# Expert-weight prefetch deepened from six to seven experts by borrowing X and MIX, with token dispatch by gather for pairs 2 to 15

A Trainium2 kernel in raw Bass, reviewed for correctness before it was run.

## The reference

~~~python
import jax, jax.numpy as jnp
from jax import lax
import numpy as np
D_MODEL = 1024
BATCH = 1
SEQ = 512
DEPTH = 1
D_MIX = D_MODEL
EPS = 1e-6
GLA_HEADS = 4
GLA_DK = D_MODEL // 32
GLA_DV = D_MODEL // 16
GLA_QK = GLA_HEADS * GLA_DK
GLA_W = GLA_HEADS * GLA_DV
GLA_RANK = 16
GLA_TAU = 16.0
GLA_CHUNK = 64
FNET_GROUPS = 4
FNET_DG = D_MODEL // 16
FNET_W = FNET_GROUPS * FNET_DG
MLA_HEADS = 8
MLA_NOPE = D_MODEL // 16
MLA_ROPE = D_MODEL // 32
MLA_V = D_MODEL // 16
MLA_Q_RANK = D_MODEL // 4
MLA_KV_RANK = D_MODEL // 8
MLA_W = MLA_HEADS * MLA_V
ROPE_THETA = 10000.0
Q_BLOCK = 128
IN_SPLITS = (GLA_QK, GLA_QK, GLA_W, GLA_W, GLA_RANK, GLA_RANK, FNET_W, MLA_Q_RANK, MLA_KV_RANK, MLA_ROPE)
IN_WIDTH = GLA_QK * 2 + GLA_W * 2 + GLA_RANK * 2 + FNET_W + MLA_Q_RANK + MLA_KV_RANK + MLA_ROPE
N_GROUPS = 4
EXPERTS_PER_GROUP = 8
N_EXPERTS = N_GROUPS * EXPERTS_PER_GROUP
TOP_K = 2
D_EXPERT = D_MODEL // 4
kernel_name = "hybrid_gla_fnet_mla_hmoe_encoder"
def rms_norm(x, g):
    xf = x.astype(jnp.float32)
    y = xf * lax.rsqrt(jnp.mean(xf * xf, axis=-1, keepdims=True) + EPS)
    return (y * g.astype(jnp.float32)).astype(x.dtype)
def rope_tables(positions):
    inv = 1.0 / (ROPE_THETA ** (jnp.arange(0, MLA_ROPE, 2, dtype=jnp.float32) / MLA_ROPE))
    ang = positions.astype(jnp.float32)[..., None] * inv
    return jnp.cos(ang), jnp.sin(ang)
def apply_rope(x, cos, sin):
    x1, x2 = jnp.split(x.astype(jnp.float32), 2, axis=-1)
    return jnp.concatenate([x1 * cos - x2 * sin, x1 * sin + x2 * cos], axis=-1).astype(x.dtype)
def gla_direction(q, k, v, log_a, inclusive):
    B, S, H, dk = q.shape
    dv = v.shape[-1]
    C = GLA_CHUNK
    N = S // C
    f32 = jnp.float32
    qc = q.astype(f32).reshape(B, N, C, H, dk)
    kc = k.astype(f32).reshape(B, N, C, H, dk)
    vc = v.astype(f32).reshape(B, N, C, H, dv)
    b = jnp.cumsum(log_a.reshape(B, N, C, H, dk), axis=2)
    b_last = b[:, :, -1]
    q_dec = qc * jnp.exp(b)
    k_inv = kc * jnp.exp(-b)
    k_end = kc * jnp.exp(b_last[:, :, None] - b)
    mask = jnp.tril(jnp.ones((C, C), dtype=bool), 0 if inclusive else -1)
    att = jnp.where(mask, jnp.einsum('bnihd,bnjhd->bnhij', q_dec, k_inv), 0.0)
    o_intra = jnp.einsum('bnhij,bnjhv->bnihv', att, vc)
    kv = jnp.einsum('bnjhd,bnjhv->nbhdv', k_end, vc)
    decay = jnp.exp(b_last).transpose(1, 0, 2, 3)
    def step(state, inp):
        kv_n, dec_n = inp
        return dec_n[..., None] * state + kv_n, state
    _, s_prev = lax.scan(step, jnp.zeros((B, H, dk, dv), f32), (kv, decay))
    o_inter = jnp.einsum('bnihd,nbhdv->bnihv', q_dec, s_prev)
    return (o_intra + o_inter).reshape(B, S, H, dv)
def gla_mixer(q, k, v, g, a_f, a_b, wa_f, ba_f, wa_b, ba_b, norm_g):
    B, S, _ = q.shape
    qh = q.reshape(B, S, GLA_HEADS, GLA_DK) * (GLA_DK ** -0.5)
    kh = k.reshape(B, S, GLA_HEADS, GLA_DK)
    vh = v.reshape(B, S, GLA_HEADS, GLA_DV)
    log_af = (jax.nn.log_sigmoid((a_f @ wa_f + ba_f).astype(jnp.float32)) / GLA_TAU).reshape(B, S, GLA_HEADS, GLA_DK)
    log_ab = (jax.nn.log_sigmoid((a_b @ wa_b + ba_b).astype(jnp.float32)) / GLA_TAU).reshape(B, S, GLA_HEADS, GLA_DK)
    o_f = gla_direction(qh, kh, vh, log_af, True)
    o_b = jnp.flip(gla_direction(jnp.flip(qh, 1), jnp.flip(kh, 1), jnp.flip(vh, 1), jnp.flip(log_ab, 1), False), 1)
    o = rms_norm(o_f + o_b, norm_g).reshape(B, S, GLA_W)
    return (o * jax.nn.silu(g.astype(jnp.float32))).astype(q.dtype)
def fnet_mixer(u, w_mix):
    B, S, _ = u.shape
    uf = u.astype(jnp.float32).reshape(B, S, FNET_GROUPS, FNET_DG)
    f = jnp.fft.fft2(uf, axes=(1, 3), norm='ortho').real
    y = jnp.einsum('bsgc,gcd->bsgd', f, w_mix.astype(jnp.float32))
    return y.reshape(B, S, FNET_W).astype(u.dtype)
def mla_mixer(c_q, c_kv, k_r, cos, sin, q_norm_g, w_uq, kv_norm_g, w_ukv):
    B, S, _ = c_q.shape
    q = (rms_norm(c_q, q_norm_g) @ w_uq).reshape(B, S, MLA_HEADS, MLA_NOPE + MLA_ROPE)
    q_nope = q[..., :MLA_NOPE]
    q_rope = apply_rope(q[..., MLA_NOPE:], cos[:, :, None], sin[:, :, None])
    kv = (rms_norm(c_kv, kv_norm_g) @ w_ukv).reshape(B, S, MLA_HEADS, MLA_NOPE + MLA_V)
    k_nope = kv[..., :MLA_NOPE]
    v = kv[..., MLA_NOPE:]
    k_rope = apply_rope(k_r, cos, sin)
    scale = (MLA_NOPE + MLA_ROPE) ** -0.5
    nb = S // Q_BLOCK
    qn_blocks = q_nope.reshape(B, nb, Q_BLOCK, MLA_HEADS, MLA_NOPE).transpose(1, 0, 2, 3, 4)
    qr_blocks = q_rope.reshape(B, nb, Q_BLOCK, MLA_HEADS, MLA_ROPE).transpose(1, 0, 2, 3, 4)
    def attend(blk):
        qn, qr = blk
        s = (jnp.einsum('bqhd,bkhd->bhqk', qn, k_nope, preferred_element_type=jnp.float32)
             + jnp.einsum('bqhr,bkr->bhqk', qr, k_rope, preferred_element_type=jnp.float32)) * scale
        p = jax.nn.softmax(s, axis=-1)
        return jnp.einsum('bhqk,bkhv->bqhv', p.astype(v.dtype), v)
    o = lax.map(attend, (qn_blocks, qr_blocks))
    return o.transpose(1, 0, 2, 3, 4).reshape(B, S, MLA_W)
def hier_moe(h, w_rg, b_rg, w_re, b_re, w_gate, w_up, w_down):
    B, S, D = h.shape
    t = h.reshape(B * S, D)
    f32 = jnp.float32
    grp_p = jax.nn.softmax((t @ w_rg + b_rg).astype(f32), axis=-1)
    grp_w, grp_idx = lax.top_k(grp_p, 1)
    exp_logits = (t @ w_re + b_re).astype(f32).reshape(-1, N_GROUPS, EXPERTS_PER_GROUP)
    in_grp = jnp.einsum('tg,tge->te', jax.nn.one_hot(grp_idx[:, 0], N_GROUPS, dtype=f32), exp_logits)
    e_w, e_idx = lax.top_k(jax.nn.softmax(in_grp, axis=-1), TOP_K)
    e_w = e_w / jnp.sum(e_w, axis=-1, keepdims=True)
    expert_id = grp_idx * EXPERTS_PER_GROUP + e_idx
    combine = jnp.sum(jax.nn.one_hot(expert_id, N_EXPERTS, dtype=f32) * (grp_w * e_w)[..., None], axis=1)
    y = jnp.zeros(t.shape, f32)
    for e in range(N_EXPERTS):
        he = jax.nn.silu(t @ w_gate[e]) * (t @ w_up[e])
        y = y + combine[:, e:e + 1] * (he @ w_down[e]).astype(f32)
    return y.reshape(B, S, D).astype(h.dtype)
def setup_inputs(seed: int = 0) -> dict:
    key = jax.random.key(seed)
    ks = jax.random.split(key, 32)
    nrm = lambda k, shape, s: jax.random.normal(k, shape, jnp.float32) * s
    gain = lambda k, shape: 1.0 + 0.02 * jax.random.normal(k, shape, jnp.float32)
    L = DEPTH
    x = jax.random.normal(ks[0], (BATCH, SEQ, D_MODEL), jnp.float32)
    positions = (jnp.arange(SEQ, dtype=jnp.int32)[None, :]
                 + jax.random.randint(ks[1], (BATCH, 1), 0, 1024, dtype=jnp.int32))
    return {
        "x": x,
        "positions": positions,
        "norm1_g": gain(ks[2], (L, D_MODEL)),
        "w_in": nrm(ks[3], (L, D_MODEL, IN_WIDTH), D_MODEL ** -0.5),
        "gla_wa_f": nrm(ks[4], (L, GLA_RANK, GLA_QK), GLA_RANK ** -0.5),
        "gla_ba_f": nrm(ks[5], (L, GLA_QK), 0.1),
        "gla_wa_b": nrm(ks[6], (L, GLA_RANK, GLA_QK), GLA_RANK ** -0.5),
        "gla_ba_b": nrm(ks[7], (L, GLA_QK), 0.1),
        "gla_norm_g": gain(ks[8], (L, GLA_DV)),
        "fnet_w": nrm(ks[9], (L, FNET_GROUPS, FNET_DG, FNET_DG), FNET_DG ** -0.5),
        "mla_q_norm_g": gain(ks[10], (L, MLA_Q_RANK)),
        "mla_w_uq": nrm(ks[11], (L, MLA_Q_RANK, MLA_HEADS * (MLA_NOPE + MLA_ROPE)), MLA_Q_RANK ** -0.5),
        "mla_kv_norm_g": gain(ks[12], (L, MLA_KV_RANK)),
        "mla_w_ukv": nrm(ks[13], (L, MLA_KV_RANK, MLA_HEADS * (MLA_NOPE + MLA_V)), MLA_KV_RANK ** -0.5),
        "w_out": nrm(ks[14], (L, D_MIX, D_MODEL), D_MIX ** -0.5),
        "norm2_g": gain(ks[15], (L, D_MODEL)),
        "moe_w_rg": nrm(ks[16], (L, D_MODEL, N_GROUPS), D_MODEL ** -0.5),
        "moe_b_rg": nrm(ks[17], (L, N_GROUPS), 0.01),
        "moe_w_re": nrm(ks[18], (L, D_MODEL, N_EXPERTS), D_MODEL ** -0.5),
        "moe_b_re": nrm(ks[19], (L, N_EXPERTS), 0.01),
        "moe_w_gate": nrm(ks[20], (L, N_EXPERTS, D_MODEL, D_EXPERT), D_MODEL ** -0.5),
        "moe_w_up": nrm(ks[21], (L, N_EXPERTS, D_MODEL, D_EXPERT), D_MODEL ** -0.5),
        "moe_w_down": nrm(ks[22], (L, N_EXPERTS, D_EXPERT, D_MODEL), D_EXPERT ** -0.5),
        "final_norm_g": gain(ks[23], (D_MODEL,)),
    }
def reference(x, positions, norm1_g, w_in, gla_wa_f, gla_ba_f, gla_wa_b, gla_ba_b, gla_norm_g, fnet_w,
              mla_q_norm_g, mla_w_uq, mla_kv_norm_g, mla_w_ukv, w_out, norm2_g, moe_w_rg, moe_b_rg,
              moe_w_re, moe_b_re, moe_w_gate, moe_w_up, moe_w_down, final_norm_g):
    cos, sin = rope_tables(positions)
    split_at = [int(i) for i in np.cumsum(IN_SPLITS)[:-1]]
    for l in range(DEPTH):
        xn = rms_norm(x, norm1_g[l])
        proj = xn @ w_in[l]
        gq, gk, gv, gg, gaf, gab, fu, cq, ckv, kr = jnp.split(proj, split_at, axis=-1)
        o_gla = gla_mixer(gq, gk, gv, gg, gaf, gab, gla_wa_f[l], gla_ba_f[l], gla_wa_b[l], gla_ba_b[l], gla_norm_g[l])
        o_fnet = fnet_mixer(fu, fnet_w[l])
        o_mla = mla_mixer(cq, ckv, kr, cos, sin, mla_q_norm_g[l], mla_w_uq[l], mla_kv_norm_g[l], mla_w_ukv[l])
        x = x + jnp.concatenate([o_gla, o_fnet, o_mla], axis=-1) @ w_out[l]
        x = x + hier_moe(rms_norm(x, norm2_g[l]), moe_w_rg[l], moe_b_rg[l], moe_w_re[l], moe_b_re[l],
                         moe_w_gate[l], moe_w_up[l], moe_w_down[l])
    return rms_norm(x, final_norm_g)
_drawn_inputs = setup_inputs
def setup_inputs(seed=0):
    import zlib
    import numpy as np
    out = dict(_drawn_inputs(seed))
    spreads = {}
    factors = {'gla_ba_b': 3.368,
     'gla_norm_g': 37.336,
     'mla_q_norm_g': 5.451,
     'mla_kv_norm_g': 8.0,
     'moe_b_rg': 52.168,
     'moe_b_re': 30.048,
     'final_norm_g': 8.45,
     'gla_wa_f': 3.16,
     'gla_ba_f': 6.002,
     'gla_wa_b': 3.155,
     'norm2_g': 8.0}
    for name, (base, spread) in spreads.items():
        noise = np.random.default_rng([zlib.crc32(name.encode()), seed]).standard_normal(out[name].shape)
        drawn = base * np.exp(spread * noise) if base else spread * noise
        out[name] = __import__('jax').numpy.asarray(drawn.astype(out[name].dtype))
    for name, factor in factors.items():
        out[name] = (out[name] * factor).astype(out[name].dtype)
    return out
~~~

## The kernel before

This version passed the check below.

Parts that the change does not touch are left out, as marked.

~~~python
from contextlib import ExitStack
import numpy as np
import concourse.bass as bass
from concourse import mybir
F32 = mybir.dt.float32
I32 = mybir.dt.int32
ALU = mybir.AluOpType
ACT = mybir.ActivationFunctionType
AX = mybir.AxisListType.X
P = 128
D = 1024
S = 512
T = S // P
C = D // P
EPS = 1e-6
GQ, GK, GV, GG, GA, FU, CQ, CKV, KR, W_IN = 0, 128, 256, 512, 768, 800, 1056, 1312, 1440, 1472
GH, GDK, GDV, TAU, CHUNK = 4, 32, 64, 16.0, 64
NCH = S // CHUNK
FREQ = S // 2 + 1
MH, NOPE, ROPE, MV = 8, 64, 32, 64
QD = NOPE + ROPE
HALF = ROPE // 2
NG, EPG, NE, DE = 4, 8, 32, 256
BLOCK = 64
RING = 4
FIRST = RING + 2
TURNS = (NE - FIRST) // RING
GATHERED = (2, 3, 4)
OVB = S // BLOCK
STACK, ONE_UP, SMALL = 65, 65 + NG + NE, 65 + NG + NE + BLOCK
EMPTY = 4096.0
NBIG = -1.0e30
MAGIC = 12582912.0
TWO_PI_PARTS = (6.28125, 0.0019350051879882812, 3.019916e-07, -1.9551e-11)
def psum_plan():
    plan, fills, frees = {}, [0] * 8, [0] * 8
    def use(key, bank, readers=1, fill=1):
        fills[bank] += fill
        before = frees[bank]
        frees[bank] += readers
        plan[key] = (bank, fills[bank], before, frees[bank])
    turn = [0]
    def ring(key, readers=1):
        use(key, turn[0] % 8, readers)
        turn[0] += 1
    for c in range(C):
# ... lines 47 to 107 left out
OUT_ORDER = [("out", 0, 0), ("out", 0, 1), ("out", 1, 0), ("T", 0), ("out", 1, 1), ("Lf", 0), ("out", 2, 0),
# ... lines 109 to 111 left out
def attention_order():
# ... lines 113 to 122 left out
    return steps
def picked(pair):
    return pair not in GATHERED
def picks(pair):
    return sum(picked(q) for q in range(pair + 1))
def shape_constants():
    k = np.arange(S)
# ... lines 130 to 152 left out
    rank = np.tile(np.arange(NE) - 100.0, (P, 1))
    return {"c_rank": rank.astype(f), "c_ident": np.eye(P, dtype=f), "c_dft": dft.astype(f), "c_chan": chan.astype(f),
            "c_mask": mask.astype(np.int32), "c_tri": tri.astype(f), "c_small": small.astype(f)}
def encoder_kernel(nc, d, out):
    ctx = ExitStack()
    with ctx:
        def sb(name, shape, dt=F32):
            return ctx.enter_context(nc.sbuf_tensor(name, shape, dt))
        def sem(name):
            return ctx.enter_context(nc.semaphore(name))
        PLAN, FILLS, FREES = psum_plan()
        x_v = d["x"].rearrange("b (t p) n -> p (b t) n", p=P)
        out_v = out.rearrange("b (t p) n -> p (b t) n", p=P)
        w_in_v = d["w_in"][0].rearrange("(p c) n -> p c n", c=C)
        w_out_v = d["w_out"][0].rearrange("(c p) n -> p c n", c=C)
        w_gate_v = d["moe_w_gate"][0].rearrange("e (p c) n -> e p (c n)", c=C)
        w_up_v = d["moe_w_up"][0].rearrange("e (p c) n -> e p (c n)", c=C)
        w_down_v = d["moe_w_down"][0].rearrange("e (c p) n -> e p c n", c=2)
        x2_d = nc.dram_tensor("x2_scratch", (S, D), F32, kind="Internal").ap()
        list_d = nc.dram_tensor("list_scratch", (NE * S, 1), F32, kind="Internal").ap()
        y_d = nc.dram_tensor("y_scratch", (2 * S, D), F32, kind="Internal").ap()
        x2_rows = x2_d.rearrange("t (h n) -> (t h) n", h=2)
        y_rows = y_d.rearrange("t (h n) -> (t h) n", h=2)
        X = sb("X", [P, T, D])
        MIX = sb("MIX", [P, T, D])
        XT = sb("XT", [P, C * S])
        WO = sb("WO", [P, C * D])
        EW = sb("EW", [P, RING, 3, C * DE])
        G = sb("G", [P, 5632])
        ident = sb("ident", [P, P])
        mask = sb("mask", [P, 2, P], I32)
        tri = sb("tri", [P, 2, P])
        small = sb("small", [P, SMALL])
        pos1 = sb("pos1", [P, T, NE])
        rank = sb("rank", [P, NE])
        wr = sb("wr", [P, C, 64])
        rbias = sb("rbias", [P, NG + NE])
        gain1 = sb("gain1", [P, C])
        gainq = sb("gainq", [P, 2])
        gainkv = sb("gainkv", [P, 1])
# ... lines 193 to 201 left out
        def view(region, start, shape):
            n = 1
            for s in shape:
                n *= s
            ap = region[:, start:start + n]
            if len(shape) == 1:
                return ap
            names = "abcd"[:len(shape)]
            return ap.rearrange(f"p ({' '.join(names)}) -> p {' '.join(names)}",
                                **{k: s for k, s in zip(names[1:], shape[1:])})
        xnT = view(XT, 0, (C, S))
        att = view(XT, 0, (T, GH, P))
        kend_tok = view(XT, 2048, (2, T, P))
        state = view(XT, 3072, (2, NCH, GDV))
        wof = WO[:, :]
        dft = view(WO, 0, (2, T, FREQ))
        AB = view(WO, 4096, (2, 2, S))
        gexp = view(WO, 6144, (2, 2, S))
        q_diag = view(WO, 0, (2, T, GH, P))
        state_diag = view(WO, 4096, (2, NCH, GH, GDV))
        osq = view(XT, 2048, (T, GH * GDV))
# ... lines 223 to 228 left out
        V = view(ew01, 8192, (T, MH * MV))
# ... lines 230 to 259 left out
        rs = sb("rs", [P, T * MH])
        ri = sb("ri", [P, T * MH])
        lfill = sb("lfill", [P, P])
        held = sb("held", [P, 2])
        g2b = view(G, 4608, (D,))
        sqj = view(G, 3584, (D,))
        tot = sb("tot", [P, 2, NCH])
        dec = sb("dec", [P, 2, NCH])
        xeT = view(WO, 6144, (2, C, P))
        sel = view(G, 4608, (2, T, 2, BLOCK))
        sel0 = view(G, 2560, (T, 2, BLOCK))
        Y = view(G, 2560, (2, 512))
        hs = view(G, 3584, (2, P))
        hg = view(G, 3840, (2, P))
        hT = view(G, 4096, (2, 2, BLOCK))
        gfb = view(XT, 0, (D,))
        xg = [G[:, 2048:2560], G[:, 4608:5120]]
        gu_at = [EW[:, s, 0:2].rearrange("p w n -> p (w n)") for s in range(RING)]
        gu_at += [WO[:, 0:2 * C * DE], XT[:, 0:2 * C * DE]]
        dn_at = [EW[:, s, 2] for s in range(RING)] + [WO[:, 2 * C * DE:3 * C * DE], G[:, 0:C * DE]]
        lg = view(G, 0, (T, NG + NE))
        rt = view(G, 160, (T, 14, NE))
        mska = view(G, 2048, (T, NE))
        oh = view(G, 2176, (T, 2, NE))
        lst = G[0:NE, 2432:2560]
        rn2 = view(G, 3080, (T, 8))
        lv = view(G, 4352, (3, NE))
        lf = view(G, 3120, (2, P))
        ovl = view(G, 4448, (4,))
        ov_g = sb("ov_g", [P, 1], I32)
        ov_s = sb("ov_s", [P, 1], I32)
        junk = XT
        ywide = EW[:, :].rearrange("p r w n -> p (r w n)")
        ypair = view(ywide, 0, (T, 2, D))
        banks = [ctx.enter_context(nc.psum_tensor(f"bank{b}", [P, 512], F32)) for b in range(8)]
        bank_full = [sem(f"bank_full{b}") for b in range(8)]
        bank_free = [sem(f"bank_free{b}") for b in range(8)]
        x_landed = [sem(f"x_landed{t}") for t in range(T)]
# ... lines 298 to 342 left out
        x2_ready = sem("x2_ready")
        x2_stored = sem("x2_stored")
        logit_ready = sem("logit_ready")
        rexp_ready = sem("rexp_ready")
# ... lines 347 to 355 left out
        sel_ready = sem("sel_ready")
        gu_landed = [sem(f"gu_landed{s}") for s in range(FIRST)]
        dn_landed = [sem(f"dn_landed{s}") for s in range(FIRST)]
        xe_full = sem("xe_full")
        xe_ready = sem("xe_ready")
        gu_full = sem("gu_full")
        silu_done = sem("silu_done")
        hg_ready = sem("hg_ready")
        hT_full = sem("hT_full")
        hT_ready = sem("hT_ready")
        y_full = sem("y_full")
        y_ready = sem("y_ready")
        y_stored = [sem(f"y_stored{s}") for s in range(2)]
        ov_w = sem("ov_w")
        ov_list = sem("ov_list")
        ov_idx = sem("ov_idx")
        ov_x = sem("ov_x")
        ov_xt = sem("ov_xt")
        ov_xc = sem("ov_xc")
        ov_gu = sem("ov_gu")
        ov_silu = sem("ov_silu")
        ov_hg = sem("ov_hg")
        ov_hT = sem("ov_hT")
        ov_hc = sem("ov_hc")
        ov_y = sem("ov_y")
        ov_yc = sem("ov_yc")
        ov_stored = sem("ov_stored")
        moe_done = sem("moe_done")
        pair_landed = [[sem(f"pair_landed{t}_{r}") for r in range(2)] for t in range(T)]
        root_ready = sem("root_ready")
        out_ready = sem("out_ready")
        out_stored = sem("out_stored")
        def open_bank(key):
            b, _, before, _ = PLAN[key]
            if before:
                nc.tensor.wait_ge(bank_free[b], before)
            return banks[b]
        def close_bank(ins, key):
            ins.then_inc(bank_full[PLAN[key][0]], 1)
        def filled(eng, key):
            b, full, _, _ = PLAN[key]
            eng.wait_ge(bank_full[b], full)
            return banks[b]
        def free_bank(ins, key):
            ins.then_inc(bank_free[PLAN[key][0]], 1)
        def drained(eng, key):
            b, _, _, after = PLAN[key]
            eng.wait_ge(bank_free[b], after)
# ... lines 404 to 410 left out
        N_CONSTS = 12
        block = ctx.enter_context(nc.Block())
        @block.sync
        def _(sp):
            sp.dma_start(small[:, :], d["c_small"]).then_inc(first_landed, 16)
            sp.dma_start(posi[:, :],
                         d["positions"].rearrange("b (t p) -> p (b t)", p=P),
                         allow_slow_non_contiguous=True).then_inc(first_landed, 16)
            sp.dma_start(ident[:, :], d["c_ident"]).then_inc(first_landed, 16)
            sp.dma_start(gain1[:, :], d["norm1_g"][0].rearrange("(p c) -> p c", c=C)).then_inc(first_landed, 16)
# ... lines 421 to 460 left out
            sp.dma_start(w_out_sb[:, C // 2:], w_out_v[:, C // 2:]).then_inc(wout_landed, 16)
            def load_gate_up(place, e):
                one = isinstance(e, int)
                for w, src in enumerate((w_gate_v, w_up_v)):
                    sp.dma_start(gu_at[place][:, w * C * DE:(w + 1) * C * DE],
                                 src[e] if one else src[e].rearrange("e p n -> p (e n)")).then_inc(gu_landed[place], 16)
            def load_down(place, e):
                one = isinstance(e, int)
                sp.dma_start(dn_at[place].rearrange("p (c n) -> p c n", c=2),
                             w_down_v[e] if one else w_down_v[e].rearrange("e p c n -> p (e c) n")).then_inc(dn_landed[place], 16)
            for h in range(MH):
                drained(sp, ("qT", h))
            for s in (2, 3):
                load_gate_up(s, s)
                load_down(s, s)
            for t in range(T):
                drained(sp, ("O", t))
            for s in (0, 1):
                load_gate_up(s, s)
                load_down(s, s)
            for t in range(T):
                if t == T - 1:
                    for u in range(T):
                        for n in range(2):
                            drained(sp, ("out", u, n))
                    load_gate_up(RING, RING)
                    load_down(RING, RING)
                sp.wait_ge(x2_ready, t + 1)
                sp.dma_start(x2_d[t * P:(t + 1) * P, :], MIX[:, t, :]).then_inc(x2_stored, 16)
            for t in range(T):
                drained(sp, ("Lf", t))
            load_gate_up(RING + 1, RING + 1)
            sp.wait_ge(scattered, 16 * 2 * T)
            for i in range(2):
                sp.dma_start(lst[:, i * BLOCK:(i + 1) * BLOCK],
                             list_d.rearrange("(e s) o -> e (s o)", e=NE)[:, 0:BLOCK]).then_inc(list_loaded, 16)
            sp.wait_ge(idx_ready, 1)
            load_down(RING + 1, RING + 1)
            for s in range(RING):
                sp.wait_ge(gu_full, s + 1)
                load_gate_up(s, FIRST + s)
                sp.wait_ge(y_full, s + 1)
                load_down(s, FIRST + s)
            with sp.Fori(1, TURNS) as i:
                for s in range(RING):
                    e = i * RING + (FIRST + s)
                    sp.wait_ge(gu_full, i * RING + (FIRST + s - RING + 1))
                    load_gate_up(s, bass.ds(e, 1))
                    sp.wait_ge(y_full, i * RING + (FIRST + s - RING + 1))
                    load_down(s, bass.ds(e, 1))
            for e in range(FIRST + TURNS * RING, NE):
                sp.wait_ge(gu_full, e - RING + 1)
                load_gate_up((e - FIRST) % RING, e)
                sp.wait_ge(y_full, e - RING + 1)
                load_down((e - FIRST) % RING, e)
            sp.dma_start(gfb, d["final_norm_g"].partition_broadcast(P)).then_inc(gf_landed, 16)
            sp.wait_ge(nmax_ready, 1)
            sp.wait_ge(y_full, NE)
            with sp.If(sp.value_load(nmax[0:1, 0:1]) > BLOCK):
                with sp.Fori(0, NE) as e:
                    with sp.Fori(0, OVB) as k:
                        for q in range(2):
                            sp.wait_ge(held_done, e * (OVB * 3) + k * 3 + 1)
                            sp.dma_start(ovl[q * BLOCK:(q + 1) * BLOCK, 0:1],
                                         list_d[bass.ds(e * S + k * BLOCK, BLOCK), :]).then_inc(ov_list, 16)
                        for w, src in enumerate((w_gate_v, w_up_v)):
                            sp.wait_ge(ov_y, e * OVB + k + 1)
                            sp.dma_start(EW[:, 0, w], src[bass.ds(e, 1)].rearrange("e p n -> p (e n)")).then_inc(ov_w, 16)
                        sp.dma_start(EW[:, 0, 2].rearrange("p (c n) -> p c n", c=2),
                                     w_down_v[bass.ds(e, 1)].rearrange("e p c n -> p (e c) n")).then_inc(ov_w, 16)
            sp.wait_ge(moe_done, 1)
            for t in range(T):
                for r in range(2):
# ... lines 534 to 539 left out
        def _(pe):
            pe.wait_ge(first_landed, 64)
            for t in range(T):
                pe.wait_ge(xn_ready, t + 1)
                for c in range(C):
                    if t == 0:
                        open_bank(("xT", c))
                    mm = pe.transpose(banks[PLAN[("xT", c)][0]][:, t * P:(t + 1) * P], MIX[:, t, c:D:C], ident[:, :])
                    if t == T - 1:
                        close_bank(mm, ("xT", c))
# ... lines 550 to 738 left out
            for step in OUT_ORDER:
# ... lines 740 to 768 left out
                elif kind == "pick":
# ... lines 770 to 773 left out
                    for c in range(C):
# ... lines 775 to 777 left out
                        if t == T - 1 and c % 4 == 3:
                            mm.then_inc(xe_full, 1)
                else:
                    pe.wait_ge(picks_ready, t + 1)
# ... lines 782 to 812 left out
            def down(place, par):
# ... lines 814 to 819 left out
                return mm
            def expert(e, r, pick, turns, place, loads, prev, prev_loads):
                known = isinstance(e, int)
                par = r % 2
                pe.wait_ge(gu_landed[place], loads * 32)
                pe.wait_ge(xe_ready, e + (2 - par))
                if not (known and e < 2):
                    pe.wait_ge(hg_ready, e - 1)
                gate_up(place, par, r // 2).then_inc(gu_full, 1)
                if known and e == 0:
                    pe.wait_ge(list_loaded, 32)
                    ps = open_bank("listT")
                    close_bank(pe.transpose(ps[:, 0:NE], lst, ident[0:NE, 0:NE]), "listT")
                if not (known and e >= NE - 2):
                    pe.wait_ge(xe_ready, e + 1)
                    if pick:
                        pe.wait_ge(sel_ready, turns)
                        select(par, 1 - r // 2).then_inc(xe_full, 1)
                    else:
                        pe.wait_ge(xg_landed[par], turns * 16)
                        tokens(par, par).then_inc(xe_full, 1)
                if not (known and e < 1):
                    last_down(e - 1, prev, prev_loads, 1 - par)
                pe.wait_ge(hg_ready, e + 1)
                if not (known and e < 2):
                    pe.wait_ge(hT_ready, e - 1)
                if known and e == 0:
                    drained(pe, "listT")
                transpose_h(par).then_inc(hT_full, 1)
            def last_down(e, place, loads, par):
                pe.wait_ge(dn_landed[place], loads * 16)
                pe.wait_ge(hT_ready, e + 1)
                if not (isinstance(e, int) and e < 2):
                    pe.wait_ge(y_ready, e - 1)
                down(place, par).then_inc(y_full, 1)
            def place(e):
                return (e, 1) if e < FIRST else ((e - FIRST) % RING, (e - FIRST) // RING + 2)
            def known_expert(e):
                nxt = e // 2 + 1
                expert(e, e % 4, picked(nxt), picks(nxt) + T - 1 if picked(nxt) else nxt + 1 - picks(nxt), *place(e), *place(e - 1))
            drained(pe, "count")
            for t in range(T):
                drained(pe, ("pos", t))
                drained(pe, ("L", t))
            for e in range(FIRST + RING):
                known_expert(e)
            with pe.Fori(1, TURNS) as i:
                for s in range(RING):
                    e = FIRST + s
                    expert(i * RING + e, e % 4, True, i * (RING // 2) + (picks(e // 2 + 1) + T - 1),
                           s, i + 2, (s - 1) % RING, i + (2 if s else 1))
            for e in range(FIRST + TURNS * RING, NE):
                known_expert(e)
            last_down(NE - 1, *place(NE - 1), (NE - 1) % 2)
            pe.wait_ge(nmax_ready, 1)
            pe.wait_ge(y_ready, NE)
            with pe.If(pe.value_load(nmax[0:1, 0:1]) > BLOCK):
                pe.nop().then_inc(ov_y, 1)
                with pe.Fori(0, NE * OVB) as n:
                    pe.wait_ge(ov_x, n * 16 + 16)
                    tokens(0, 0).then_inc(ov_xt, 1)
                    pe.wait_ge(ov_w, n * 48 + 48)
                    pe.wait_ge(ov_xc, n + 1)
                    gate_up(0, 0, 0).then_inc(ov_gu, 1)
                    pe.wait_ge(ov_hg, n + 1)
                    transpose_h(0).then_inc(ov_hT, 1)
                    pe.wait_ge(ov_hc, n + 1)
                    down(0, 0).then_inc(ov_y, 1)
        @block.scalar
        def _(act):
# ... lines 890 to 1010 left out
            for step in OUT_ORDER:
                kind, t = step[0:2]
                if kind == "out":
# ... lines 1014 to 1018 left out
                    if n == 1:
                        root_guess(rn2[:, t, 2:3], rn2[:, t, 1:2])
                elif kind == "T":
                    for q in range(1 if t == T - 1 else 2):
                        ps = filled(act, ("x2T", t, q))
                        free_bank(act.activation(xnT[:, 4 * q:4 * q + 4, t * P:(t + 1) * P],
                                                 ps[:, :].rearrange("p (c n) -> p c n", c=4), ACT.Copy), ("x2T", t, q))
                elif kind == "Lf":
                    ps = filled(act, step)
                    if t >= 2:
                        act.wait_ge(bank_full[PLAN[("L", t - 2)][0]], PLAN[("L", t - 2)][1])
                    free_bank(act.activation(lf[:, t % 2], ps[:, 0:P], ACT.Copy), step)
                elif kind == "pos":
                    act.wait_ge(logit_ready, 2 * t + 1)
                    act.activation(rt[:, t, 1, 0:NG], lg[:, t, 0:NG], ACT.Exp, bias=rt[:, t, 0, 3:4],
# ... lines 1034 to 1036 left out
            act.preload_act_table_set("silu_and_others")
            def expert(e, slot):
                act.wait_ge(gu_full, e + 1)
                if not (isinstance(e, int) and e < 2):
                    act.wait_ge(hg_ready, e - 1)
                act.activation(hs[:, slot % 2], banks[2 + slot % 2][:, 0:P], ACT.Silu).then_inc(silu_done, 1)
# ... lines 1043 to 1045 left out
            def copy_tokens(k, half, buf, pick):
                act.wait_ge(xe_full, k + 1)
                if pick:
                    ins = act.activation(xeT[:, buf, 4 * half:4 * half + 4],
                                         banks[half][:, :].rearrange("p (j s) -> p j s", j=4), ACT.Copy)
                else:
                    ins = copy_gathered(buf, half)
                ins.then_inc(xe_ready, 1)
            for half in range(2):
                copy_tokens(half, half, 0, True)
            def step(e, s, pick):
                expert(e, s)
                if not (isinstance(e, int) and e >= NE - 2):
                    copy_tokens(e + 2, s % 2, 1 - s // 2, pick)
            for e in range(2 * RING):
                step(e, e % RING, picked(e // 2 + 1))
            with act.Fori(2, NE // RING - 1) as i:
                for s in range(RING):
                    step(i * RING + s, s, True)
            for e in range(NE - RING, NE):
                step(e, e % RING, picked(e // 2 + 1))
            act.wait_ge(nmax_ready, 1)
            act.wait_ge(y_ready, NE)
            with act.If(act.value_load(nmax[0:1, 0:1]) > BLOCK):
                with act.Fori(0, NE * OVB) as n:
                    act.wait_ge(ov_xt, n + 1)
                    copy_gathered(0, 0).then_inc(ov_xc, 1)
                    act.wait_ge(ov_gu, n + 1)
                    act.activation(hs[:, 0], banks[2][:, 0:P], ACT.Silu).then_inc(ov_silu, 1)
            act.preload_act_table_set("natural_log_exp_and_others")
            for t in range(T):
                act.wait_ge(x3_ready, t + 1)
                act.activation(sqj, X[:, t, :], ACT.Square, accum_out=stat[:, 48 + t:49 + t]).then_inc(squares_ready, 1)
                act.wait_ge(squares_ready, SQ3 + t + 1)
                root_guess(stat[:, 56 + t:57 + t], stat[:, 52 + t:53 + t])
        @block.vector
        def _(dve):
# ... lines 1083 to 1087 left out
            def refine(guess, var, tmp, count=None):
                dve.wait_ge(guess_ready, count or norms[0])
                link(dve.tensor_tensor(tmp, guess, guess, ALU.mult))
                link(dve.scalar_tensor_tensor(tmp, tmp, -0.5, var, ALU.mult, ALU.mult))
# ... lines 1092 to 1105 left out
            for t in range(T):
                for u in ((0, 1) if t == 0 else (t + 1,) if t < T - 1 else ()):
                    dve.wait_ge(squares_ready, u + 1)
                    variance(stat[:, 4 + u:5 + u], stat[:, u:u + 1], D)
                    dve.wait_ge(var_ready, norms[0])
                refine(stat[:, 8 + t:9 + t], stat[:, 4 + t:5 + t], stat[:, 12 + t:13 + t], t + 1)
                dve.wait_ge(x_landed[t], 16)
                dve.tensor_scalar(MIX[:, t, :], X[:, t, :], stat[:, 8 + t:9 + t], None, ALU.mult).then_inc(xn_ready, 1)
            for c in range(1, C, 2):
                ps = filled(dve, ("xT", c))
# ... lines 1116 to 1237 left out
            for i in range(T * MH + 6):
                if i < T * MH:
                    ps = filled(dve, ("S", i))
                    dve.tensor_reduce(nm[:, i:i + 1], ps[:, :], AX, ALU.max, negate=True).then_inc(neg_max, 1)
                if 1 <= i <= T * MH:
                    normalise(i - 1)
# ... lines 1244 to 1253 left out
            def first_max(vals, k, t, r, onehot, m):
# ... lines 1255 to 1259 left out
                return dve.tensor_scalar(onehot, a, b, None, ALU.is_equal)
            def choose(first, buf):
                e = slice(first, first + 2) if isinstance(first, int) else bass.ds(first, 2)
                dve.tensor_tensor(sel[:, buf], pos1[:, :, e].unsqueeze(3).to_broadcast([P, T, 2, BLOCK]),
                                  small[:, ONE_UP:].unsqueeze(1).unsqueeze(1).to_broadcast([P, T, 2, BLOCK]),
                                  ALU.is_equal).then_inc(sel_ready, 1)
            for step in OUT_ORDER:
# ... lines 1267 to 1294 left out
                elif kind == "L":
# ... lines 1296 to 1299 left out
                    ohg, l32 = rt[:, t, 2, 0:NG], rt[:, t, 4]
                    dve.tensor_reduce(sc[:, 3:4], lg[:, t, 0:NG], AX, ALU.max, negate=True).then_inc(logit_ready, 1)
                    link(first_max(lg[:, t, 0:NG], NG, t, 3, ohg, sc[:, 2:3]))
                    link(dve.tensor_scalar(ohg, ohg, -NBIG, NBIG, ALU.mult, ALU.add))
# ... lines 1304 to 1331 left out
            dve.tensor_copy(nmax[:, :], lv[:, 0, 0:1]).then_inc(nmax_ready, 1)
            choose(2, 1)
            ps = filled(dve, "listT")
            dve.wait_ge(nmax_ready, 1)
# ... lines 1336 to 1341 left out
            def gated(e, slot):
                dve.wait_ge(silu_done, e + 1)
                if not (isinstance(e, int) and e < 2):
                    dve.wait_ge(hT_full, e - 1)
                dve.tensor_tensor(hg[:, slot % 2], hs[:, slot % 2], banks[2 + slot % 2][:, P:2 * P],
                                  ALU.mult).then_inc(hg_ready, 1)
            def copy_h(e, slot):
                dve.wait_ge(hT_full, e + 1)
                if not (isinstance(e, int) and e < 2):
                    dve.wait_ge(y_full, e - 1)
                dve.tensor_copy(hT[:, slot % 2].rearrange("p m s -> p (m s)"),
                                banks[6 + slot % 2][:, 0:P]).then_inc(hT_ready, 1)
            def copy_y(e, turn2, slot):
                dve.wait_ge(y_full, e + 1)
                if not (isinstance(e, int) and e < 2):
                    dve.wait_ge(y_stored[slot % 2], turn2 * 16)
                dve.tensor_copy(Y[:, slot % 2], banks[4 + slot % 2][:, :]).then_inc(y_ready, 1)
            def step(e, turn, s):
                known = isinstance(e, int)
                gated(e, s)
                if not (known and e < 1):
                    copy_y(e - 1, turn * (RING // 2) + (s - 1) // 2, (s - 1) % RING)
                copy_h(e, s)
                if s % 2 == 0 and not (known and (e + 4 >= NE or not picked(e // 2 + 2))):
                    dve.wait_ge(xe_full, e + 2)
                    choose(e + 4, s // 2)
            for e in range(2 * RING):
                step(e, e // RING, e % RING)
            with dve.Fori(2, NE // RING - 1) as i:
                for s in range(RING):
                    step(i * RING + s, i, s)
            for e in range(NE - RING, NE):
                step(e, NE // RING - 1, e % RING)
            copy_y(NE - 1, (NE - 1) // 2, RING - 1)
            dve.wait_ge(nmax_ready, 1)
            with dve.If(dve.value_load(nmax[0:1, 0:1]) > BLOCK):
                with dve.Fori(0, NE * OVB) as n:
                    dve.wait_ge(ov_list, n * 32 + 32)
                    dve.tensor_scalar(ovl[:, 1:2], ovl[:, 0:1], float(S), -2.0 * S, ALU.is_ge, ALU.mult).then_inc(ov_tmp, 1)
                    dve.tensor_scalar(ovl[:, 2:3], ovl[:, 0:1], 2.0, small[:, 40:41], ALU.mult, ALU.add).then_inc(ov_tmp, 1)
                    dve.wait_ge(ov_tmp, n * 2 + 2)
                    dve.tensor_copy(ov_s[:, :], ovl[:, 2:3]).then_inc(ov_idx, 1)
                    dve.tensor_tensor(ov_g[:, :], ovl[:, 2:3], ovl[:, 1:2], ALU.add).then_inc(ov_idx, 1)
                    dve.wait_ge(ov_silu, n + 1)
# ... lines 1386 to 1388 left out
                    dve.wait_ge(ov_y, n + 2)
                    dve.tensor_copy(Y[:, 0], banks[4][:, :]).then_inc(ov_yc, 1)
            def mean_square(t):
                dve.wait_ge(squares_ready, SQ3 + t + 1)
                variance(stat[:, 52 + t:53 + t], stat[:, 48 + t:49 + t], D)
                dve.wait_ge(var_ready, norms[0])
            def root(t):
                dve.wait_ge(guess_ready, norms[0])
                guess, tmp = stat[:, 56 + t:57 + t], stat[:, 60 + t:61 + t]
                link(dve.tensor_tensor(tmp, guess, guess, ALU.mult))
                link(dve.scalar_tensor_tensor(tmp, tmp, -0.5, stat[:, 52 + t:53 + t], ALU.mult, ALU.mult))
                dve.scalar_tensor_tensor(guess, tmp, 1.5, guess, ALU.add, ALU.mult).then_inc(root_ready, 1)
            def finish(t):
                dve.wait_ge(root_ready, t + 1)
                dve.scalar_tensor_tensor(X[:, t, :], X[:, t, :], stat[:, 56 + t:57 + t], gfb,
                                         ALU.mult, ALU.mult).then_inc(out_ready, 1)
            dve.wait_ge(gf_landed, 16)
            for t in range(T):
                dve.wait_ge(pair_landed[t][0], 16)
                link(dve.scalar_tensor_tensor(X[:, t, :], ypair[:, t, 0], wts[:, t, 0:1], X[:, t, :], ALU.mult, ALU.add))
                if t >= 1:
                    mean_square(t - 1)
                dve.wait_ge(pair_landed[t][1], 16)
                dve.scalar_tensor_tensor(X[:, t, :], ypair[:, t, 1], wts[:, t, 1:2], X[:, t, :],
                                         ALU.mult, ALU.add).then_inc(x3_ready, 1)
                if t >= 1:
                    root(t - 1)
                    finish(t - 1)
            mean_square(T - 1)
            root(T - 1)
            finish(T - 1)
        @block.gpsimd
        def _(pool):
            link = linker(pool, pool_chain)
            def hold():
                pool.tensor_tensor(held[:, 0:1], held[:, 1:2], held[:, 1:2], ALU.add).then_inc(held_done, 1)
            pool.memset(held[:, :], 0.0).then_inc(held_done, 1)
# ... lines 1426 to 1458 left out
            for i in range(4):
                drained(pool, ("AB", i))
            pool.memset(WO[:, 0:4096], 0.0).then_inc(diag_zero, 1)
            for t in range(T):
                drained(pool, ("fy", t))
            for dd in range(2):
                drained(pool, ("kendT", dd))
            pool.memset(WO[:, 4096:], 0.0).then_inc(diag_zero, 1)
            for t in range(T):
                drained(pool, ("o", t))
            pool.tensor_tensor(MIX[:, :, 0:256], MIX[:, :, 0:256], vg[:, :, 256:512], ALU.mult).then_inc(gla_out, 1)
            pool.wait_ge(list_filled, 16)
            for t in range(T):
                pool.wait_ge(dest_ready, t + 1)
                for r in range(2):
                    pool.indirect_dma_start(list_d, bass.IndirectOffsetOnAxis(ap=dest[:, t, r:r + 1], axis=0),
                                            small[:, 41 + 2 * t + r:42 + 2 * t + r], None,
                                            bounds_check=NE * S - 1, oob_is_err=False).then_inc(scattered, 16)
            pool.wait_ge(idx_ready, 1)
            def scatter(e):
                pool.wait_ge(y_ready, e + 1)
                pool.indirect_dma_start(y_rows, bass.IndirectOffsetOnAxis(ap=sidx[:, e:e + 1], axis=0),
                                        Y[:, e % 2], None,
                                        bounds_check=4 * S - 1, oob_is_err=False).then_inc(y_stored[e % 2], 16)
            def gather(e):
                if e >= 2 * GATHERED[0] + 2:
                    pool.wait_ge(xe_full, e - 1)
                pool.indirect_dma_start(xg[e % 2], None, x2_rows,
                                        bass.IndirectOffsetOnAxis(ap=gidx[:, e:e + 1], axis=0),
                                        bounds_check=2 * S - 1, oob_is_err=False).then_inc(xg_landed[e % 2], 16)
            pool.wait_ge(x2_stored, 16 * T)
            gathers = list(range(2 * GATHERED[0], 2 * GATHERED[-1] + 2))
            for e in gathers[:2]:
# ... lines 1492 to 1499 left out
            with pool.If(pool.value_load(nmax[0:1, 0:1]) > BLOCK):
                with pool.Fori(0, NE * OVB) as n:
# ... lines 1502 to 1504 left out
                    pool.indirect_dma_start(xg[0], None, x2_rows,
                                            bass.IndirectOffsetOnAxis(ap=ov_g[:, 0:1], axis=0),
                                            bounds_check=2 * S - 1, oob_is_err=False).then_inc(ov_x, 16)
                    pool.wait_ge(held_done, n * 3 + 2)
                    pool.wait_ge(ov_yc, n + 1)
                    hold()
                    pool.indirect_dma_start(y_rows, bass.IndirectOffsetOnAxis(ap=ov_s[:, 0:1], axis=0),
                                            Y[:, 0], None,
                                            bounds_check=4 * S - 1, oob_is_err=False).then_inc(ov_stored, 16)
                    pool.wait_ge(held_done, n * 3 + 3)
                    pool.wait_ge(ov_stored, n * 16 + 16)
# ... lines 1516 to 1518 left out
_INS = ["x", "positions", "norm1_g", "w_in", "gla_wa_f", "gla_ba_f", "gla_wa_b", "gla_ba_b", "gla_norm_g", "fnet_w",
        "mla_q_norm_g", "mla_w_uq", "mla_kv_norm_g", "mla_w_ukv", "w_out", "norm2_g", "moe_w_rg", "moe_b_rg",
        "moe_w_re", "moe_b_re", "moe_w_gate", "moe_w_up", "moe_w_down", "final_norm_g"]
def kernel(**inputs):
# ... lines 1523 to 1530 left out
    for name, a in given.items():
        arrays[f"in_{name}"] = a
        aps[name] = nc.dram_tensor(f"in_{name}", a.shape, _mybir.dt.from_np(a.dtype), kind="ExternalInput").ap()
    out = nc.dram_tensor("out_0", (1, S, D), F32, kind="ExternalOutput").ap()
# ... lines 1535 to 1537 left out
~~~

## The change

The change gives the expert-weight pipeline a seventh preloaded place. The residual `X` is spilled to a DRAM scratch, its SBUF space holds one expert's gate and up weights, half of `MIX` holds that expert's down weights, and `X` is reloaded before the final combine. Every expert pair from 2 on now takes its tokens by indirect gather instead of a one-hot selection matmul, which frees `MIX` early and takes the selection work off the vector engine. The weight loads are also reordered, so that the next expert's gate and up weights are requested before the previous expert's down weights.

~~~diff
--- before.py
+++ after.py
@@ -22,11 +22,11 @@
 HALF = ROPE // 2
 NG, EPG, NE, DE = 4, 8, 32, 256
 BLOCK = 64
 RING = 4
-FIRST = RING + 2
+FIRST = RING + 3
 TURNS = (NE - FIRST) // RING
-GATHERED = (2, 3, 4)
+GATHERED = tuple(range(2, NE // 2))
 OVB = S // BLOCK
 STACK, ONE_UP, SMALL = 65, 65 + NG + NE, 65 + NG + NE + BLOCK
 EMPTY = 4096.0
 NBIG = -1.0e30
@@ -170,8 +170,9 @@
         w_down_v = d["moe_w_down"][0].rearrange("e (c p) n -> e p c n", c=2)
         x2_d = nc.dram_tensor("x2_scratch", (S, D), F32, kind="Internal").ap()
         list_d = nc.dram_tensor("list_scratch", (NE * S, 1), F32, kind="Internal").ap()
         y_d = nc.dram_tensor("y_scratch", (2 * S, D), F32, kind="Internal").ap()
+        xres_d = nc.dram_tensor("xres_scratch", (S, D), F32, kind="Internal").ap()
         x2_rows = x2_d.rearrange("t (h n) -> (t h) n", h=2)
         y_rows = y_d.rearrange("t (h n) -> (t h) n", h=2)
         X = sb("X", [P, T, D])
         MIX = sb("MIX", [P, T, D])
@@ -274,10 +275,11 @@
         hT = view(G, 4096, (2, 2, BLOCK))
         gfb = view(XT, 0, (D,))
         xg = [G[:, 2048:2560], G[:, 4608:5120]]
         gu_at = [EW[:, s, 0:2].rearrange("p w n -> p (w n)") for s in range(RING)]
-        gu_at += [WO[:, 0:2 * C * DE], XT[:, 0:2 * C * DE]]
-        dn_at = [EW[:, s, 2] for s in range(RING)] + [WO[:, 2 * C * DE:3 * C * DE], G[:, 0:C * DE]]
+        gu_at += [WO[:, 0:2 * C * DE], XT[:, 0:2 * C * DE], X[:, :, :].rearrange("p t n -> p (t n)")]
+        dn_at = [EW[:, s, 2] for s in range(RING)] + [WO[:, 2 * C * DE:3 * C * DE], G[:, 0:C * DE],
+                                                      MIX[:, 0:2, :].rearrange("p t n -> p (t n)")]
         lg = view(G, 0, (T, NG + NE))
         rt = view(G, 160, (T, 14, NE))
         mska = view(G, 2048, (T, NE))
         oh = view(G, 2176, (T, 2, NE))
@@ -381,8 +383,10 @@
         ov_yc = sem("ov_yc")
         ov_stored = sem("ov_stored")
         moe_done = sem("moe_done")
         pair_landed = [[sem(f"pair_landed{t}_{r}") for r in range(2)] for t in range(T)]
+        x_spilled = sem("x_spilled")
+        x_back = [sem(f"x_back{t}") for t in range(T)]
         root_ready = sem("root_ready")
         out_ready = sem("out_ready")
         out_stored = sem("out_stored")
         def open_bank(key):
@@ -486,34 +490,54 @@
                     load_gate_up(RING, RING)
                     load_down(RING, RING)
                 sp.wait_ge(x2_ready, t + 1)
                 sp.dma_start(x2_d[t * P:(t + 1) * P, :], MIX[:, t, :]).then_inc(x2_stored, 16)
+                sp.dma_start(xres_d[t * P:(t + 1) * P, :], X[:, t, :]).then_inc(x_spilled, 16)
             for t in range(T):
                 drained(sp, ("Lf", t))
             load_gate_up(RING + 1, RING + 1)
+            sp.wait_ge(x_spilled, 16 * T)
+            load_gate_up(RING + 2, RING + 2)
             sp.wait_ge(scattered, 16 * 2 * T)
             for i in range(2):
                 sp.dma_start(lst[:, i * BLOCK:(i + 1) * BLOCK],
                              list_d.rearrange("(e s) o -> e (s o)", e=NE)[:, 0:BLOCK]).then_inc(list_loaded, 16)
+            sp.wait_ge(gu_full, 1)
+            load_gate_up(0, FIRST)
             sp.wait_ge(idx_ready, 1)
             load_down(RING + 1, RING + 1)
-            for s in range(RING):
-                sp.wait_ge(gu_full, s + 1)
-                load_gate_up(s, FIRST + s)
-                sp.wait_ge(y_full, s + 1)
-                load_down(s, FIRST + s)
-            with sp.Fori(1, TURNS) as i:
+            sp.wait_ge(gu_full, 2)
+            load_gate_up(1, FIRST + 1)
+            sp.wait_ge(xe_full, 4)
+            sp.wait_ge(x2_stored, 16 * T)
+            load_down(RING + 2, RING + 2)
+            sp.wait_ge(y_full, 1)
+            load_down(0, FIRST)
+            for e in range(FIRST + 2, FIRST + 2 * RING):
+                was = e - RING if e >= FIRST + RING else e - FIRST
+                sp.wait_ge(gu_full, was + 1)
+                load_gate_up((e - FIRST) % RING, e)
+                was = e - 1 - RING if e - 1 >= FIRST + RING else e - 1 - FIRST
+                sp.wait_ge(y_full, was + 1)
+                load_down((e - 1 - FIRST) % RING, e - 1)
+            with sp.Fori(2, TURNS) as i:
                 for s in range(RING):
                     e = i * RING + (FIRST + s)
                     sp.wait_ge(gu_full, i * RING + (FIRST + s - RING + 1))
                     load_gate_up(s, bass.ds(e, 1))
-                    sp.wait_ge(y_full, i * RING + (FIRST + s - RING + 1))
-                    load_down(s, bass.ds(e, 1))
-            for e in range(FIRST + TURNS * RING, NE):
+                    e = i * RING + (FIRST + s - 1)
+                    sp.wait_ge(y_full, i * RING + (FIRST + s - RING))
+                    load_down((s - 1) % RING, bass.ds(e, 1))
+            last = FIRST + TURNS * RING
+            for e in range(last, NE):
                 sp.wait_ge(gu_full, e - RING + 1)
                 load_gate_up((e - FIRST) % RING, e)
-                sp.wait_ge(y_full, e - RING + 1)
-                load_down((e - FIRST) % RING, e)
+                sp.wait_ge(y_full, e - RING)
+                load_down((e - 1 - FIRST) % RING, e - 1)
+            sp.wait_ge(y_full, NE - RING)
+            load_down((NE - 1 - FIRST) % RING, NE - 1)
+            for t in range(T):
+                sp.dma_start(X[:, t, :], xres_d[t * P:(t + 1) * P, :]).then_inc(x_back[t], 16)
             sp.dma_start(gfb, d["final_norm_g"].partition_broadcast(P)).then_inc(gf_landed, 16)
             sp.wait_ge(nmax_ready, 1)
             sp.wait_ge(y_full, NE)
             with sp.If(sp.value_load(nmax[0:1, 0:1]) > BLOCK):
@@ -865,9 +889,10 @@
                 known_expert(e)
             with pe.Fori(1, TURNS) as i:
                 for s in range(RING):
                     e = FIRST + s
-                    expert(i * RING + e, e % 4, True, i * (RING // 2) + (picks(e // 2 + 1) + T - 1),
+                    nxt = e // 2 + 1
+                    expert(i * RING + e, e % 4, False, i * (RING // 2) + (nxt + 1 - picks(nxt)),
                            s, i + 2, (s - 1) % RING, i + (2 if s else 1))
             for e in range(FIRST + TURNS * RING, NE):
                 known_expert(e)
             last_down(NE - 1, *place(NE - 1), (NE - 1) % 2)
@@ -1060,9 +1085,9 @@
             for e in range(2 * RING):
                 step(e, e % RING, picked(e // 2 + 1))
             with act.Fori(2, NE // RING - 1) as i:
                 for s in range(RING):
-                    step(i * RING + s, s, True)
+                    step(i * RING + s, s, False)
             for e in range(NE - RING, NE):
                 step(e, e % RING, picked(e // 2 + 1))
             act.wait_ge(nmax_ready, 1)
             act.wait_ge(y_ready, NE)
@@ -1361,11 +1386,8 @@
                 gated(e, s)
                 if not (known and e < 1):
                     copy_y(e - 1, turn * (RING // 2) + (s - 1) // 2, (s - 1) % RING)
                 copy_h(e, s)
-                if s % 2 == 0 and not (known and (e + 4 >= NE or not picked(e // 2 + 2))):
-                    dve.wait_ge(xe_full, e + 2)
-                    choose(e + 4, s // 2)
             for e in range(2 * RING):
                 step(e, e // RING, e % RING)
             with dve.Fori(2, NE // RING - 1) as i:
                 for s in range(RING):
@@ -1403,8 +1425,9 @@
                 dve.scalar_tensor_tensor(X[:, t, :], X[:, t, :], stat[:, 56 + t:57 + t], gfb,
                                          ALU.mult, ALU.mult).then_inc(out_ready, 1)
             dve.wait_ge(gf_landed, 16)
             for t in range(T):
+                dve.wait_ge(x_back[t], 16)
                 dve.wait_ge(pair_landed[t][0], 16)
                 link(dve.scalar_tensor_tensor(X[:, t, :], ypair[:, t, 0], wts[:, t, 0:1], X[:, t, :], ALU.mult, ALU.add))
                 if t >= 1:
                     mean_square(t - 1)
~~~

## The check

The check is the build for the chip, then a run in the instruction-level simulator with its race detector on. The run must end, and the outputs must be finite and agree with the reference within bounds. The ways it can end:

A. it passes
B. a data race: two accesses to the same memory (SBUF, PSUM or DRAM) that nothing orders, a PSUM bank conflict among them
C. a semaphore race: a wait that different increments can meet, or an increment or clear that is not ordered with a wait and can change what the wait sees
D. deadlock or hang: instructions wait on each other for ever, whether the build finds the cycle, the simulator stops, or the run times out
E. NaN or inf turns up in an output or on the way
F. wrong values: finite, but they differ from the reference by more than the check allows
G. a read of memory that was never written or still holds another tile's data, or an access out of bounds
H. the build refuses the kernel: no space, an operand or instruction that the hardware rules do not allow, or a check of the builder such as low-precision accumulation
I. the chip stops the program with an error

## The review, before the run

**New constants.** `FIRST` = 7, so `TURNS` = 25 // 4 = 6 and `FIRST + TURNS * RING` = 31. Before, these were 6, 6 and 30. `GATHERED` is 2..15, so `picks(p)` = 2 for pairs 1 to 15. `gathers` is `range(4, 32)`.

**X as weight place 6.**
- Size: `X` has 4 × 1024 = 4096 columns, which equals `2 * C * DE`.
- The spill follows `sp.wait_ge(x2_ready, t + 1)`. The load into `X` follows `sp.wait_ge(x_spilled, 16 * T)`, the full total of all four DMAs.
- The reload follows `sp.wait_ge(y_full, NE - RING)` = 28, long after expert 6's `gate_up`. The vector engine waits on `x_back[t]`, one semaphore per tile. Safe.

**MIX as down place 6.** The load waits `xe_full` 4 and `x2_stored` 64. `xe_full` reaches 2 in the "pick" steps and 4 after experts 0 and 1 select pair 1. That is the last selection, hence the last tensor-engine read of `MIX`. Safe.

**SP load order.**
- Static part: experts 7 and 8 wait `gu_full` 1 and 2. For e = 9..14 the wait is `was + 1`, with `was` = 2, 3, 7, 8, 9, 10, which are the previous owners of the slots.
- `Fori(2, TURNS)`: e = 15..30 waits `gu_full` e − 3. The down load of e − 1 waits `y_full` (e − 1) − 3, in slot `(s - 1) % RING`. Correct.
- Tail: expert 31 goes to slot 0 after `gu_full` 28. Down 30 goes to slot 3 after `y_full` 27, and down 31 to slot 0 after `y_full` 28. Correct.
- Moving `idx_ready` behind `gu_full` 1 makes no cycle, because `listT` is transposed after expert 0's `gate_up` and the list loads precede it.

**PE landing counts.** In the loop, e = 11 expects `gu_landed[0]` at 3 × 32, and its predecessor 10 expects `dn_landed[3]` at 2 × 16. Both match `place()`.

**Selection buffers.** Dropping `choose(e + 4, …)` is safe: no pair after 1 uses `sel`, so `xg[1]` at G 4608 no longer competes with it. `sel_ready` 5 for pair 1 is still reached.

**ScalarE.** Its loop covers e = 8..27 with `pick` False, and 28..31 are static. The guard `e >= NE - 2` therefore holds for 30 and 31, and `xe_ready` totals 32.

**PE expert loop (least trust).** The guard that stops dispatch for experts past the end is `if not (known and e >= NE - 2):`, with `known = isinstance(e, int)`. It works only if experts 30 and 31 are emitted by `known_expert`.

Before, `pe.Fori(1, TURNS)` covered 10..29 and the tail `range(30, 32)` covered both. Now the loop covers 11..30 and the tail covers only 31. Expert 30 is i = 5, s = 3, where `e` is a loop expression, so the guard does not apply. PE emits the dispatch for a nonexistent expert 32.

- `pe.wait_ge(xe_ready, e + 1)` asks for 31, which ScalarE reaches.
- Here e = `FIRST + s` = 10, so `nxt` = 6 and `nxt + 1 - picks(nxt)` = 5. `turns` = 5 × 2 + 5 = 15.
- `r` = 10 % 4 = 2, so `par` = 0 and the wait is `xg_landed[0]` ≥ 15 × 16 = 240.
- Only `gather(e)` increments `xg_landed[e % 2]`. The even entries of `range(4, 32)` number 14, so the semaphore stops at 224. The overflow gathers use `ov_x`.

PE stops inside expert 30, before `last_down(29)`. `y_full` never reaches 32, so the `y_full` NE wait on SP and the `y_ready` NE waits on PE and ScalarE are never met. One iteration earlier, i = 5, s = 2 (expert 29) waits `xg_landed[1]` ≥ 14 × 16 = 224, which is met by gather 31. The overrun is exactly one dispatch.

**Partly unseen.** The Pool interleaving of gathers and scatters is left out. `gather(e)` waits `xe_full` e − 1, the right release for its buffer. The list ends at 31, so that code should not supply a fifteenth even gather. No new SBUF is allocated, and about seven semaphores are added.

A 1%, B 2%, C 1%, D 93%, E 0.5%, F 1%, G 0.5%, H 0.5%, I 0.5%.

Forecast: D

## The result

The version deadlocked.

~~~text
DeadlockException: Deadlock detected!
simulate(): machine quiescent with 13 timeline(s) still parked — deadlock:
  core 0 I-2146: parked on DeviceAcquire { device: Engine { engine: PE, component: WAIT_STAGE }, role: OTHER, parts: DeviceParts { mask: 65535, mode: 0 } }
  core 0 I-2146: parked on SemWait { wait: SyncWait { sync_type: semaphore, id: 178, ant_name: Some("xg_landed0"), wait_mode: sem_ge_reg, wait_value: None, wait_reg: Some("PE_tmp_2143") }, receive_overhead_ns: 29 }
  core 0 I-2147: parked on DeviceAcquire { device: Engine { engine: PE, component: WAIT_STAGE }, role: OTHER, parts: DeviceParts { mask: 65535, mode: 0 } }
  core 0 I-2148: parked on DeviceAcquire { device: Engine { engine: PE, component: WAIT_STAGE }, role: OTHER, parts: DeviceParts { mask: 65535, mode: 0 } }
  core 0 I-2149: parked on DeviceAcquire { device: Engine { engine: PE, component: WAIT_STAGE }, role: OTHER, parts: DeviceParts { mask: 65535, mode: 0 } }
  core 0 I-2152: parked on DeviceAcquire { device: Engine { engine: PE, component: WAIT_STAGE }, role: OTHER, parts: DeviceParts { mask: 65535, mode: 0 } }
  core 0 I-2856: parked on SemWait { wait: SyncWait { sync_type: semaphore, id: 197, ant_name: Some("gu_full"), wait_mode: sem_ge_imm, wait_value: Some(32), wait_reg: None }, receive_overhead_ns: 4 }
  core 0 I-291: parked on SemWait { wait: SyncWait { sync_type: semaphore, id: 202, ant_name: Some("y_full"), wait_mode: sem_ge_imm, wait_value: Some(32), wait_reg: None }, receive_overhead_ns: 0 }
  core 0 I-3860: parked on SemWait { wait: SyncWait { sync_type: semaphore, id: 202, ant_name: Some("y_full"), wait_mode: sem_ge_imm, wait_value: Some(30), wait_reg: None }, receive_overhead_ns: 11 }
  core 0 I-4350: parked on SemWait { wait: SyncWait { sync_type: semaphore, id: 203, ant_name: Some("y_ready"), wait_mode: sem_ge_imm, wait_value: Some(30), wait_reg: None }, receive_overhead_ns: 8 }
  The program has branches, so an instruction said to be still to come may never run.
  Core 0: PE is stuck at I-2146 (Matmult, kernel.py:824): xg_landed0 (Sem178) is 224 and must be >= 240. Everything found on this core that adds to it has run; PL I-4327 (DMACopy, kernel.py:1509) is the last in program order.
  Core 0: DVE is stuck at I-3860 (EventSemaphore, just before kernel.py:1383): y_full (Sem202) is 29 and must be >= 30. PE I-2033 (Matmult, kernel.py:842) adds 1 on each pass of its loop, and PE is stuck in that loop at I-2146; 5 more instructions would add to it.
[cut]
~~~

## The repair

A later version passed the same check. Against the failing version:

~~~diff
--- before.py
+++ after.py
@@ -881,25 +881,25 @@
             def known_expert(e):
                 nxt = e // 2 + 1
                 expert(e, e % 4, picked(nxt), picks(nxt) + T - 1 if picked(nxt) else nxt + 1 - picks(nxt), *place(e), *place(e - 1))
             drained(pe, "count")
             for t in range(T):
                 drained(pe, ("pos", t))
                 drained(pe, ("L", t))
             for e in range(FIRST + RING):
                 known_expert(e)
-            with pe.Fori(1, TURNS) as i:
+            with pe.Fori(1, TURNS - 1) as i:
                 for s in range(RING):
                     e = FIRST + s
                     nxt = e // 2 + 1
                     expert(i * RING + e, e % 4, False, i * (RING // 2) + (nxt + 1 - picks(nxt)),
                            s, i + 2, (s - 1) % RING, i + (2 if s else 1))
-            for e in range(FIRST + TURNS * RING, NE):
+            for e in range(FIRST + (TURNS - 1) * RING, NE):
                 known_expert(e)
             last_down(NE - 1, *place(NE - 1), (NE - 1) % 2)
             pe.wait_ge(nmax_ready, 1)
             pe.wait_ge(y_ready, NE)
             with pe.If(pe.value_load(nmax[0:1, 0:1]) > BLOCK):
                 pe.nop().then_inc(ov_y, 1)
                 with pe.Fori(0, NE * OVB) as n:
                     pe.wait_ge(ov_x, n * 16 + 16)
                     tokens(0, 0).then_inc(ov_xt, 1)
~~~

## Which parts matter

Each of these was run through the same check:

- only the part of the repair at lines 890 to 890 (from `with pe.Fori(1, TURNS) as i:`) of the failing version: deadlocked, as before
- only the part of the repair at lines 896 to 896 (from `for e in range(FIRST + TURNS * RING, NE):`) of the failing version: deadlocked, as before

## Why

**The lines.** The fault comes from three places taken together. `FIRST = RING + 3` leaves `TURNS` at 6 but moves the experts of the PE loop and the start of its tail up by one. PE still uses `with pe.Fori(1, TURNS) as i:` and the tail `for e in range(FIRST + TURNS * RING, NE):`. The function `expert` stops dispatch only under `if not (known and e >= NE - 2):`, where `known = isinstance(e, int)`.

**Why it worked before.** With `FIRST` 6 and `TURNS` 6, the loop ran experts 10 to 29 and the tail ran 30 and 31 as Python integers. The guard then skipped dispatch for exactly the two experts that have no expert `e + 2`.

With `FIRST` 7, `TURNS` is still 6. The loop runs 11 to 30 and the tail holds only 31. Expert 30 is now a loop expression, `known` is false, and PE emits the dispatch for an expert 32.

**The wait.** Expert 30 is i = 5, s = 3. There `e = FIRST + s` is 10, `nxt` is 6, `nxt + 1 - picks(nxt)` is 5, and `turns` is 5 × 2 + 5 = 15. `par` is 0, so `pe.wait_ge(xg_landed[par], turns * 16)` asks `xg_landed[0]` for 240.

The list `gathers` is 4 to 31, with 14 even entries, so that semaphore ends at 14 × 16 = 224. These are the tool's numbers. No other trip of the loop asks `xg_landed[0]` for 240; i = 5, s = 1 (expert 28) asks for 224.

**Order of events.** In `expert(30)` PE issues `gate_up`, which brings `gu_full` to 31. It passes `xe_ready` 31 and then meets the wait for 240. The call `last_down(e - 1, ...)` for expert 29 comes after that wait. On Pool's side every gather that adds to the semaphore has already run, as the tool says. So this is a missing increment, not a cycle.

The other engines stop as a consequence:
- DVE is parked on `y_full` 30, the `copy_y` of expert 29; `y_full` is 29.
- The wait on `y_ready` 30 matches `scatter(29)`, since DVE can no longer copy that result.
- The wait on `gu_full` 32 matches ScalarE's `expert(31)`.
- The wait on `y_full` 32 matches `sp.wait_ge(y_full, NE)`.

**The repair.** Both changed lines are needed, as the runs of parts show.
- `pe.Fori(1, TURNS - 1)` ends the loop at expert 26.
- `range(FIRST + (TURNS - 1) * RING, NE)` makes 27 to 31 known experts, so the guard holds for 30 and 31.

The weight arguments do not change for the moved experts, nor do the gather arguments of experts 27 to 29; those of expert 30 are no longer used. `place(27)` is (0, 7), as the loop's `i + 2` gave. Expert 29 still waits for gather turn 14. Only the dispatch for expert 32 disappears, so this is a cure.

**The parts alone.** The second line alone leaves the loop running to 30, with the same wait for 240.

The first line alone drops experts 27 to 30: PE goes from 26 to 31. By count, PE then waits for the eighth load in slot 0, while SP first waits in its tail for `gu_full` 28. `gu_full` stands at 27. That run's message is not printed, so this stopping point is a deduction.

**Not involved.** The repair leaves the spill of `X`, the borrowed `MIX`, SP's new load order, and the ScalarE and DVE loops as they were, and the repaired version passes with them.

## On a chip

It would hang on a chip as well: PE would wait for a semaphore value that no remaining instruction can produce. This rests on the code's counts and on the Trainium skill's page "Debugging Trainium Hangs", which gives unsatisfiable semaphore waits as a cause of kernel hangs; no chip run is shown.

## The review in hindsight

The review forecast D for the right reason. The deciding step was to recompute which experts the PE loop covers under the new `FIRST` and to test the `known` guard against that range: "Now the loop covers 11..30 and the tail covers only 31." The counts of 240 wanted and 224 available then matched the tool exactly, and so did the stop before `last_down(29)`.

One detail of the aftermath was loose. The review listed "the `y_ready` NE waits on PE and ScalarE" among the waits that are never met. PE is stopped well before its own such wait. ScalarE should stop earlier too: its `act.wait_ge(gu_full, e + 1)` for expert 31 needs 32, which fits the parked wait on `gu_full`. This does not affect the forecast.

## What to carry to other kernels

When a pipeline depth changes, recompute for every engine which iterations fall in the prologue, the runtime loop and the tail. A guard such as `known and e >= NE - 2` depends on the last iterations being Python integers, and it silently stops applying when one of them moves into the loop. For the last trip of each loop, compare the semaphore value awaited with the total number of increments that exist. When moving a loop's end, move the tail's start with it: here each half of the repair alone still deadlocked.
